# A change to a kernel

A Trainium2 kernel in Tile. Each change is traced through the code before it is run; then its result is given, and at the end why.

## The inputs

From the reference program:

~~~python
D_MODEL = 1024
BATCH = 1
SEQ = 512
DEPTH = 2
S5_WIDTH = D_MODEL // 2
S5_GROUP = 16
S5_GROUPS = S5_WIDTH // S5_GROUP
S5_STATE = 64
DT_MIN = 1e-3
DT_MAX = 1e-1
SB_WIDTH = D_MODEL - S5_WIDTH
SB_HEAD_DIM = 64
SB_HEADS = SB_WIDTH // SB_HEAD_DIM
SB_BLOCK = 128
EVEN_IN = S5_WIDTH + 3 * SB_WIDTH
CONV_WIDTH = D_MODEL
CONV_SIZE = 31
FFN_HIDDEN = 4 * D_MODEL
N_EVEN = (DEPTH + 1) // 2
N_ODD = DEPTH // 2
DEEPNORM_ALPHA = (2 * DEPTH) ** 0.25
DEEPNORM_BETA = (8 * DEPTH) ** -0.25
LN_EPS = 1e-5
kernel_name = "s5_stickbreak_conformer_deepnorm_hybrid"
~~~

The reference program's inputs, by name, type and shape:

~~~text
x: float32 [1, 512, 1024]
ln1_g: float32 [2, 1024]
ln1_b: float32 [2, 1024]
ln2_g: float32 [2, 1024]
ln2_b: float32 [2, 1024]
ffn_w1: float32 [2, 1024, 4096]
ffn_b1: float32 [2, 4096]
ffn_w2: float32 [2, 4096, 1024]
ffn_b2: float32 [2, 1024]
mix_w_in: float32 [1, 1024, 2048]
mix_b_in: float32 [1, 2048]
s5_lambda_re: float32 [1, 32, 64]
s5_lambda_im: float32 [1, 32, 64]
s5_log_dt: float32 [1, 32]
s5_b_re: float32 [1, 32, 64, 16]
s5_b_im: float32 [1, 32, 64, 16]
s5_c_re: float32 [1, 32, 16, 64]
s5_c_im: float32 [1, 32, 16, 64]
s5_d: float32 [1, 512]
s5_w_glu: float32 [1, 512, 1024]
s5_b_glu: float32 [1, 1024]
mix_w_out: float32 [1, 1024, 1024]
mix_b_out: float32 [1, 1024]
conv_w_pw1: float32 [1, 1024, 2048]
conv_b_pw1: float32 [1, 2048]
conv_w_dw: float32 [1, 31, 1024]
conv_b_dw: float32 [1, 1024]
conv_ln_g: float32 [1, 1024]
conv_ln_b: float32 [1, 1024]
conv_w_pw2: float32 [1, 1024, 1024]
conv_b_pw2: float32 [1, 1024]
~~~

## The kernel

This version passes the check below.

~~~python
import math
from contextlib import ExitStack
import concourse.bass as bass
import concourse.tile as tile
from concourse import mybir
from concourse.masks import make_identity
from concourse._compat import with_exitstack
F32 = mybir.dt.float32
F32R = mybir.dt.float32r
I32 = mybir.dt.int32
AF = mybir.ActivationFunctionType
ALU = mybir.AluOpType
PSUM = bass.MemoryType.PSUM
P = 128
T = 512
H = 256
D = 1024
KT = D // P
ALPHA = 4.0 ** 0.25
EPS = 1e-5
MAGIC = 12582912.0
LOG2E = 1.4426950408889634
LN2HI = 0.693359375
LN2LO = -2.12194440e-4
INV2PI = 0.15915494309189535
C1 = 6.28125
C2 = 0.0019350051879882812
C3 = 3.0199159819e-07
TWOPI = 6.2831850
GELU_C = 0.7978845608028654
GELU_A = 0.044715
CONV = 31
PE_TAPS = ((10,) * 6 + (12, 14), (10,) * 6 + (14, 14))
DBUFS = 6
SPLIT_TILES = 2
GLU_FIRST = True
FFN_BLOCKS = ((8, 8, 8, 8), (8, 8, 8, 4, 4))
LEAD = 5
MIX_BUFS = (3, 4, 1, 4, 3)
ORDER = "q0 s0 s1 q1 a0 s2 s3 q2 gelu a1 q3 a2 glu a3".split()
class Weights:
    def __init__(self, tc, ahead):
        self.tc, self.nc, self.ahead = tc, tc.nc, ahead
        self.slots, self.units, self.raw, self.urgent, self.fence = [], [], None, True, None
        self.done, self.got, self.chunk, self.ready = 0, 0, {}, {}
    def add_slots(self, pool, n):
        self.slots += [(pool, len(self.slots) + i) for i in range(n)]
    def prep_to(self, n):
        if self.urgent:
            with self.tc.high_priority():
                self._prep(n)
        else:
            self._prep(n)
    def _prep(self, n):
        nc = self.nc
        while self.done < min(n, len(self.units)):
            key, src, nk, ncol, off, width = self.units[self.done]
            if key not in self.chunk:
                raw = self.raw.tile([P, nk, width], F32, tag="raw", name=f"raw{self.done}", bufs=2)
                nc.sync.dma_start(raw, src)
                self.chunk[key] = raw
            raw = self.chunk[key][:, :, off : off + ncol]
            pool, s = self.slots[self.done % len(self.slots)]
            hi = pool.tile([P, nk, ncol], F32R, tag=f"whi{s}", name=f"whi{self.done}", bufs=1)
            lo = pool.tile([P, nk, ncol], F32R, tag=f"wlo{s}", name=f"wlo{self.done}", bufs=1)
            i0 = nc.scalar.copy(hi, raw).ins
            i1 = nc.vector.tensor_sub(lo, raw, hi.bitcast(F32)).ins
            if self.fence:
                self.tc.add_manual_dep(i0, self.fence[0], NOSYNC, reason="behind the layer norm")
                self.tc.add_manual_dep(i1, self.fence[1], NOSYNC, reason="behind the layer norm")
            self.ready[self.done] = (hi, lo)
            self.done += 1
    def next(self):
        self.prep_to(self.got + 1 + self.ahead)
        r = self.ready.pop(self.got)
        self.got += 1
        return r
def units_of(name, w, k0, nk, cols, width):
    ncol = 1024 // nk
    out = []
    for c in cols:
        base = c // width * width
        src = w[k0 * P : (k0 + nk) * P, base : base + width].rearrange("(k p) n -> p k n", p=P)
        out.append(((name, k0, base), src, nk, ncol, c - base, width))
    return out
SET = {AF.Sin: "trig_and_small", AF.Exp: "natural_log_exp_and_others", AF.Ln: "natural_log_exp_and_others",
       AF.Tanh: "sigmoid_and_others", AF.Sigmoid: "sigmoid_and_others", AF.Silu: "silu_and_others",
       AF.Abs_reciprocal_sqrt: "abs_reciprocal_sqrt_and_small"}
NOSYNC = mybir.DependencyInfo(mybir.DependencyClass.NoSync, mybir.DependencyReason.DATA)
class Act:
    def __init__(self, tc):
        self.tc, self.nc, self.cur, self.load, self.run = tc, tc.nc, None, None, []
    def __call__(self, out, in_, func, **kw):
        want = SET.get(func)
        if want is None:
            return self.nc.scalar.activation(out, in_, func, **kw).ins
        if want != self.cur:
            load = self.nc.scalar.preload_act_table_set(want).ins
            for name in self.run:
                self.tc.add_manual_dep(load, name, NOSYNC, reason="table set")
            self.cur, self.load, self.run = want, load, []
        ins = self.nc.scalar.activation(out, in_, func, **kw).ins
        self.tc.add_manual_dep(ins, self.load.name, NOSYNC, reason="table set")
        self.run.append(ins.name)
@with_exitstack
def kernel_body(ctx: ExitStack, tc: tile.TileContext, a: dict, out: bass.AP):
    nc = tc.nc
    act = Act(tc)
    V, S, G, PE = nc.vector, nc.scalar, nc.gpsimd, nc.tensor
    cst = ctx.enter_context(tc.tile_pool(name="cst", bufs=1))
    pgp = ctx.enter_context(tc.tile_pool(name="pgp", bufs=1))
    def const(shape, name, dt=F32):
        return cst.tile(shape, dt, tag=name, name=name)
    def page(name, dt=F32R):
        return pgp.tile([P, T], dt, tag="pg", name=name, bufs=24)
    X = [const([P, T], f"X{j}") for j in range(KT)]
    ident = const([P, P], "ident")
    make_identity(nc, ident)
    cf = const([P, P], "cf")
    ones = const([P, P], "ones")
    negs = const([P, P], "negs", F32R)
    tri = const([P, P], "tri", F32R)
    V.memset(ones, 1.0 / D)
    V.memset(cf, -1.0)
    V.tensor_copy(negs, cf)
    G.affine_select(cf, cf, pattern=[[-1, P]], compare_op=ALU.is_ge, fill=0.0, base=0, channel_multiplier=1)
    V.tensor_copy(tri, cf)
    cb = const([P, 2], "cb")
    V.memset(cb[:, 0:1], EPS)
    V.memset(cb[:, 1:2], math.pi / 2)
    eps_c, hpi_c = cb[:, 0:1], cb[:, 1:2]
    vecs = ["s5_b_glu", "mix_b_out", "ln1_g", "ln1_b", "ln2_g", "ln2_b", "ffn_b1", "ffn_b2",
            "conv_b_pw1", "conv_b_dw", "conv_ln_g", "conv_ln_b", "conv_b_pw2"]
    vrow, nrow = {}, 0
    for n in vecs:
        vrow[n] = nrow
        nrow += a[n].shape[0] * a[n].shape[1] // P
    PV = const([P, nrow], "PV")
    bq8 = const([P, 4], "bq8")
    PB = const([P, 16], "PB")
    def pv(n, i):
        if n == "mix_b_in":
            return PB[:, i : i + 1]
        return PV[:, vrow[n] + i : vrow[n] + i + 1]
    def split(hi, lo, src, eng=None):
        S.copy(hi, src)
        (eng or V).tensor_sub(lo, src, hi.bitcast(F32))
    def gemm(ps, w, ksl, xs, c0, c1, start=True, stop=True):
        hi, lo = w
        n = len(xs)
        for k in range(n):
            xh, xl = xs[k]
            for i, (u, v) in enumerate(((hi, xh), (hi, xl), (lo, xh))):
                PE.matmul(ps[:, c0:c1], u[:, k, ksl], v[:, c0:c1],
                          start=start and k == 0 and i == 0, stop=stop and k == n - 1 and i == 2)
    wpool = ctx.enter_context(tc.tile_pool(name="mw", bufs=1))
    mix = ExitStack()
    mps = mix.enter_context(tc.tile_pool(name="mps", bufs=2, space=PSUM))
    att = mix.enter_context(tc.tile_pool(name="att", bufs=2))
    s5 = mix.enter_context(tc.tile_pool(name="s5", bufs=1))
    w_in, w_glu, w_out = a["mix_w_in"][0], a["s5_w_glu"][0], a["mix_w_out"][0]
    units = units_of("u", w_in, 0, 8, range(0, 512, 128), 128)
    for o in ORDER:
        if o[0] == "q":
            for s in range(1, 4):
                units += units_of("qkv", w_in, 0, 8, [512 * s + 128 * int(o[1])], 128)
        elif o == "glu":
            for j in range(2):
                units += units_of("glu", w_glu, 0, 4, [256 * j], 256)
                units += units_of("glu", w_glu, 0, 4, [512 + 256 * j], 256)
    units += units_of("mo", w_out, 0, 4, range(0, D, 256), 256)
    def psum(tag, name, bufs):
        return mps.tile([P, T], F32, tag=tag, name=name, bufs=bufs)
    def mm(name):
        return psum("mm", name, MIX_BUFS[0])
    def zz(name):
        return psum("z", name, MIX_BUFS[1])
    def s5ps(name):
        return psum("z", name, MIX_BUFS[1])
    nat = s5.tile([96, P], F32, tag="nat", name="nat")
    V.memset(nat, 0.0)
    brow = s5.tile([16, P], F32, tag="brow", name="brow")
    S.dma_start(nat[0:16, :], a["s5_lambda_re"][0].rearrange("(r g) n -> r (g n)", g=2))
    S.dma_start(nat[16:32, :], a["s5_lambda_im"][0].rearrange("(r g) n -> r (g n)", g=2))
    nsm = s5.tile([96, 34], F32, tag="nsm", name="nsm")
    S.dma_start(nsm[32:48, 0:2], a["s5_log_dt"][0].rearrange("(r g) -> r g", g=2))
    S.dma_start(nsm[64:80, 0:32], a["s5_d"][0].rearrange("(r f) -> r f", f=32))
    S.dma_start(brow, a["mix_b_in"].rearrange("a (r f) -> (a r) f", f=P))
    V.tensor_copy(nat[32:48].rearrange("r (g n) -> r g n", g=2), nsm[32:48, 0:2].unsqueeze(2).broadcast_to([16, 2, 64]))
    V.tensor_copy(nat[64:80].rearrange("r (t f) -> r t f", t=4), nsm[64:80, 0:32].unsqueeze(1).broadcast_to([16, 4, 32]))
    xin = []
    with tc.high_priority():
        for j in range(KT):
            xt = att.tile([P, 4, P], F32, tag=("spt", "wt", "q", "k")[j % 4], name=f"xin{j}", bufs=(MIX_BUFS[3], MIX_BUFS[4], 2, 2)[j % 4])
            nc.sync.dma_start(xt, a["x"][0][:, P * j : P * (j + 1)].rearrange("(b p) f -> p b f", p=P))
            xin.append(xt)
    W = Weights(tc, 2)
    W.add_slots(wpool, 3)
    W.raw, W.units = s5, units
    W._prep(2)
    Braw = s5.tile([P, 2, 16, 16], F32, tag="Braw", name="Braw")
    Craw = [s5.tile([P, 4, P], F32, tag="sp", name=f"Craw{i}", bufs=6) for i in range(2)]
    for i, n in enumerate(("re", "im")):
        nc.sync.dma_start(Braw[:, i], a[f"s5_b_{n}"][0].rearrange("(r g) n q -> (g n) r q", g=2))
        csrc = a[f"s5_c_{n}"][0].rearrange("(i g) p n -> (g p) i n", i=4)
        for h in range(2):
            nc.sync.dma_start(Craw[i][:, :, h * 64 : (h + 1) * 64], csrc)
    rows = s5.tile([P, 2, P], F32, tag="sp", name="rows", bufs=6)
    V.memset(rows, 0.0)
    for n in vecs:
        src = a[n].rearrange("a (r f) -> (a r) f", f=P)
        r0, m = vrow[n], a[n].shape[0] * a[n].shape[1] // P
        done = 0
        while done < m:
            half, at = divmod(r0 + done, P)
            c = min(m - done, P - at)
            nc.sync.dma_start(rows[at : at + c, half, :], src[done : done + c])
            done += c
    parp = zz("parp")
    PE.transpose(parp[:, :96], nat, ident[:96, :96])
    PE.transpose(parp[:, 96:112], brow, ident[:16, :16])
    par = s5.tile([P, 96], F32, tag="par", name="par")
    V.tensor_copy(par, parp[:, :96])
    V.tensor_copy(PB, parp[:, 96:112])
    V.tensor_scalar(bq8, PB[:, 4:8], 0.125, None, op0=ALU.mult)
    xs = []
    for j in range(KT):
        ps = (mm if j % 2 else s5ps)(f"xT{j}")
        for b in range(4):
            last = PE.transpose(ps[:, b * P : (b + 1) * P], xin[j][:, b, :], ident).ins
        xh, xl = page(f"x0h{j}"), page(f"x0l{j}")
        split(xh, xl, ps)
        G.tensor_tensor(X[j], xh.bitcast(F32), xl.bitcast(F32), op=ALU.add)
        xs.append((xh, xl))
    Cd = s5.tile([P, 2, 16, 16], F32, tag="Cd", name="Cd")
    with tc.issue_after(last):
        for i in range(2):
            cp = zz(f"cp{i}")
            for b in range(4):
                PE.transpose(cp[:, b * P : (b + 1) * P], Craw[i][:, b, :], ident)
            cv = cp.rearrange("p (r g q) -> p r g q", g=2, q=16)
            for h in range(2):
                hp = slice(h * 64, h * 64 + 64)
                V.tensor_copy(Cd[hp, i], cv[hp, :, h, :])
    LR, LI, LDT, DD = par[:, 0:16], par[:, 16:32], par[:, 32:48], par[:, 64:80]
    cnt = [0]
    def small(w=16, dt=F32):
        cnt[0] += 1
        return s5.tile([P, w], dt, tag=f"sm{cnt[0]}", name=f"sm{cnt[0]}")
    def ts(o, x, s1, s2, op0, op1):
        V.tensor_scalar(o, x, s1, s2, op0=op0, op1=op1)
        return o
    def tt(o, x, y, op):
        V.tensor_tensor(o, x, y, op=op)
        return o
    def stt(o, x, s, y, op0, op1):
        V.scalar_tensor_tensor(o, x, s, y, op0=op0, op1=op1)
        return o
    def exps(x):
        xc = ts(small(), x, -87.0, 88.0, ALU.max, ALU.min)
        k = ts(small(), xc, LOG2E, MAGIC, ALU.mult, ALU.add)
        ts(k, k, MAGIC, None, ALU.subtract, ALU.bypass)
        r = stt(small(), k, -LN2HI, xc, ALU.mult, ALU.add)
        stt(r, k, -LN2LO, r, ALU.mult, ALU.add)
        s = ts(small(), r, 1.0 / math.factorial(8), None, ALU.mult, ALU.bypass)
        for n in range(7, 0, -1):
            stt(s, s, 1.0 / math.factorial(n), r, ALU.add, ALU.mult)
        ki = ts(small(16, I32), k, 127.0, 8388608.0, ALU.add, ALU.mult)
        p2 = ki.bitcast(F32)
        e = stt(small(), s, 1.0, p2, ALU.add, ALU.mult)
        m = tt(small(), s, p2, ALU.mult)
        em1 = stt(small(), p2, -1.0, m, ALU.add, ALU.add)
        return e, em1
    ts(LR, LR, -1e-4, None, ALU.min, ALU.bypass)
    dt, _ = exps(LDT)
    er, em1 = exps(tt(small(), LR, dt, ALU.mult))
    th = tt(small(), LI, dt, ALU.mult)
    kk = ts(small(), th, INV2PI, MAGIC, ALU.mult, ALU.add)
    ts(kk, kk, MAGIC, None, ALU.subtract, ALU.bypass)
    for c in (C1, C2, C3):
        stt(th, kk, -c, th, ALU.mult, ALU.add)
    sn, cs, ab = small(), small(), small()
    act(sn, th, AF.Sin, scale=0.5)
    act(ab, th, AF.Abs)
    act(cs, ab, AF.Sin, bias=hpi_c, scale=-0.5)
    t1 = tt(small(), er, sn, ALU.mult)
    mi = stt(small(), t1, 2.0, cs, ALU.mult, ALU.mult)
    tt(t1, t1, sn, ALU.mult)
    mr = stt(small(), t1, -2.0, em1, ALU.mult, ALU.add)
    d2, t2 = small(), small()
    tt(d2, LR, LR, ALU.mult)
    tt(t2, LI, LI, ALU.mult)
    tt(d2, d2, t2, ALU.add)
    V.reciprocal(d2, d2)
    cr, ci = small(), small()
    tt(cr, mr, LR, ALU.mult)
    tt(t2, mi, LI, ALU.mult)
    tt(cr, cr, t2, ALU.add)
    tt(cr, cr, d2, ALU.mult)
    tt(ci, mi, LR, ALU.mult)
    tt(t2, mr, LI, ALU.mult)
    tt(ci, ci, t2, ALU.subtract)
    tt(ci, ci, d2, ALU.mult)
    PW = s5.tile([P, 2, 5, 16], F32, tag="PW", name="PW")
    V.memset(PW[:, 0, 0, :], 1.0)
    V.memset(PW[:, 1, 0, :], 0.0)
    ts(PW[:, 0, 1, :], mr, 1.0, None, ALU.add, ALU.bypass)
    V.tensor_copy(PW[:, 1, 1, :], mi)
    def cmul(oR, oI, xR, xI, yR, yI, shape):
        m = [s5.tile(shape, F32, tag=f"cm{len(shape)}{i}", name="cm") for i in range(2)]
        tt(m[0], xR, yR, ALU.mult)
        tt(m[1], xI, yI, ALU.mult)
        oR(m[0], m[1])
        tt(m[0], xR, yI, ALU.mult)
        tt(m[1], xI, yR, ALU.mult)
        oI(m[0], m[1])
    def sub_to(o):
        return lambda x, y: tt(o, x, y, ALU.subtract)
    def add_to(o):
        return lambda x, y: tt(o, x, y, ALU.add)
    for k in (2, 3, 4):
        h = 1 if k < 4 else 2
        cmul(sub_to(PW[:, 0, k, :]), add_to(PW[:, 1, k, :]), PW[:, 0, k - h, :], PW[:, 1, k - h, :],
             PW[:, 0, h, :], PW[:, 1, h, :], [P, 16])
    EE = s5.tile([P, 2, 4, 16], F32, tag="EE", name="EE")
    crb, cib = cr.unsqueeze(1).broadcast_to([P, 4, 16]), ci.unsqueeze(1).broadcast_to([P, 4, 16])
    def rev(o, op):
        def f(x, y):
            for k in range(4):
                tt(o[:, 3 - k, :], x[:, k, :], y[:, k, :], op)
        return f
    cmul(rev(EE[:, 0], ALU.subtract), rev(EE[:, 1], ALU.add), PW[:, 0, 0:4, :], PW[:, 1, 0:4, :], crb, cib, [P, 4, 16])
    r4, u4, uh, ul = small(), small(), small(), small()
    tt(r4, er, er, ALU.mult)
    tt(r4, r4, r4, ALU.mult)
    ts(u4, th, 4.0 * INV2PI, None, ALU.mult, ALU.bypass)
    ts(kk, u4, MAGIC, MAGIC, ALU.add, ALU.subtract)
    tt(u4, u4, kk, ALU.subtract)
    ts(uh, u4, 4096.0, MAGIC, ALU.mult, ALU.add)
    ts(uh, uh, MAGIC, 1.0 / 4096.0, ALU.subtract, ALU.mult)
    tt(ul, u4, uh, ALU.subtract)
    cii = s5.tile([P, P], I32, tag="cii", name="cii")
    G.iota(cii, pattern=[[1, P]], base=0, channel_multiplier=0)
    cix = s5.tile([P, P], F32, tag="cix", name="cix")
    V.tensor_copy(cix, cii)
    def q4(x, q):
        return x[:, 4 * q : 4 * q + 4]
    def spage(name, tag="sp", bufs=6):
        return s5.tile([P, 4, P], F32, tag=tag, name=name, bufs=bufs)
    tabs = []
    for q in range(4):
        fa, fb, fr = spage(f"fa{q}"), spage(f"fb{q}"), spage(f"fr{q}")
        cb4 = cix.unsqueeze(1).broadcast_to([P, 4, P])
        V.tensor_tensor(fa, cb4, q4(uh, q).unsqueeze(2).broadcast_to([P, 4, P]), op=ALU.mult)
        V.tensor_tensor(fb, cb4, q4(ul, q).unsqueeze(2).broadcast_to([P, 4, P]), op=ALU.mult)
        ts(fr, fa, MAGIC, MAGIC, ALU.add, ALU.subtract)
        V.tensor_tensor(fa, fa, fr, op=ALU.subtract)
        V.tensor_tensor(fa, fa, fb, op=ALU.add)
        ts(fr, fa, MAGIC, MAGIC, ALU.add, ALU.subtract)
        V.tensor_tensor(fa, fa, fr, op=ALU.subtract)
        tc_, ts_ = spage(f"tc{q}", "tabc", 4), spage(f"ts{q}", "tabs", 4)
        act(ts_, fa, AF.Sin, scale=TWOPI)
        act(fb, fa, AF.Abs)
        act(tc_, fb, AF.Sin, bias=hpi_c, scale=-TWOPI)
        tabs.append((tc_, ts_))
    Gx = s5.tile([P, 2, 4, 4, 2, 16], F32, tag="Gx", name="Gx")
    Cx = s5.tile([P, 2, 4, 5, 2, 16], F32, tag="Cx", name="Cx")
    Tx = s5.tile([P, 4, P], F32, tag="Tx", name="Tx")
    Sx = s5.tile([P, 2, 4, P], F32, tag="Sx", name="Sx")
    for t_ in (Gx, Cx, Tx, Sx):
        V.memset(t_, 0.0)
    U = s5.tile([P, 16, P], F32, tag="U", name="U")
    vv = []
    def halves(o, op, neg=False):
        def f(x, y):
            for h in range(2):
                hp = slice(h * 64, h * 64 + 64)
                dst = o[hp, :, :, h, :]
                if neg:
                    stt(dst, x[hp], -1.0, y[hp], ALU.mult, op)
                else:
                    tt(dst, x[hp], y[hp], op)
        return f
    def s5_quarter(q):
        bR, bI = (q4(Braw[:, i], q).unsqueeze(2).broadcast_to([P, 4, 4, 16]) for i in range(2))
        eR, eI = (EE[:, i, :, 4 * q : 4 * q + 4].rearrange("p t r -> p r t").unsqueeze(3).broadcast_to([P, 4, 4, 16])
                  for i in range(2))
        cmul(halves(Gx[:, 0], ALU.subtract), halves(Gx[:, 1], ALU.add), eR, eI, bR, bI, [P, 4, 4, 16])
        cR, cI = (q4(Cd[:, i], q).unsqueeze(2).broadcast_to([P, 4, 5, 16]) for i in range(2))
        pR, pI = (PW[:, i, :, 4 * q : 4 * q + 4].rearrange("p t r -> p r t").unsqueeze(3).broadcast_to([P, 4, 5, 16])
                  for i in range(2))
        cmul(halves(Cx[:, 0], ALU.subtract), halves(Cx[:, 1], ALU.subtract, True), pR, pI, cR, cI, [P, 4, 5, 16])
        gt = []
        for i in range(2):
            gp = s5ps(f"gp{q}{i}")
            for r in range(4):
                PE.transpose(gp[:, r * P : (r + 1) * P], Gx[:, i, r].rearrange("p t g q -> p (t g q)"), ident)
            g_ = spage(f"gt{q}{i}", f"gt{i}", 1)
            S.copy(g_, gp.rearrange("p (r c) -> p r c", r=4))
            gt.append(g_)
        tp = s5ps(f"tp{q}")
        for r in range(4):
            for t in range(4):
                for i in range(2):
                    PE.matmul(tp[32 * t : 32 * t + 32, r * P + 32 * t : (r + 1) * P],
                              Gx[:, i, r, 3].rearrange("p g q -> p (g q)"),
                              Cx[:, i, r, 0 : 4 - t].rearrange("p t g q -> p (t g q)"),
                              start=i == 0, stop=i == 1, tile_position=(0, 32 * t))
        tpv = tp.rearrange("p (r c) -> p r c", r=4)
        for t in range(4):
            pp = slice(32 * t, 32 * t + 32)
            V.tensor_copy(Tx[pp, :, 32 * t :], tpv[pp, :, 32 * t :])
        co, si = tabs[q]
        vR, vI = s5ps(f"vR{q}"), s5ps(f"vI{q}")
        for r in range(4):
            PE.matmul(vR[:, r * P : (r + 1) * P], gt[0][:, r], U[:, 4 * q + r], start=True, stop=True)
        for r in range(4):
            PE.matmul(vI[:, r * P : (r + 1) * P], gt[1][:, r], U[:, 4 * q + r], start=True, stop=True)
        vRv, vIv = (x.rearrange("p (r c) -> p r c", r=4) for x in (vR, vI))
        m1, m2, m3, m4 = (spage(f"m{k}{q}") for k in range(4))
        tt(m1, vRv, co, ALU.mult)
        tt(m4, vRv, si, ALU.mult)
        tt(m2, vIv, si, ALU.mult)
        tt(m3, vIv, co, ALU.mult)
        G.tensor_tensor(m1, m1, m2, op=ALU.add)
        G.tensor_tensor(m3, m3, m4, op=ALU.subtract)
        for r in range(4):
            rb = r4[:, 4 * q + r : 4 * q + r + 1].broadcast_to([P, P])
            V.tensor_tensor_scan(m2[:, r], rb, m1[:, r], 0.0, op0=ALU.mult, op1=ALU.add)
            V.tensor_tensor_scan(m4[:, r], rb, m3[:, r], 0.0, op0=ALU.mult, op1=ALU.add)
        n1, n2 = spage(f"n1{q}"), spage(f"n2{q}")
        tt(m1, m2, co, ALU.mult)
        G.tensor_tensor(n1, m4, si, op=ALU.mult)
        tt(m3, m4, co, ALU.mult)
        G.tensor_tensor(n2, m2, si, op=ALU.mult)
        tt(Sx[:, 0, :, 1:], m1[:, :, : P - 1], n1[:, :, : P - 1], ALU.subtract)
        tt(Sx[:, 1, :, 1:], m3[:, :, : P - 1], n2[:, :, : P - 1], ALU.add)
        yp = s5ps(f"yp{q}")
        for r in range(4):
            o = yp[:, r * P : (r + 1) * P]
            PE.matmul(o, Tx[:, r], U[:, 4 * q + r], start=True, stop=False)
            for i in range(2):
                PE.matmul(o, Cx[:, i, r, 1:5].rearrange("p t g q -> p (t g q)"), Sx[:, i, r], start=False, stop=i == 1)
        for r in range(4):
            stt(U[:, 4 * q + r], U[:, 4 * q + r], DD[:, 4 * q + r : 4 * q + r + 1], yp[:, r * P : (r + 1) * P], ALU.mult, ALU.add)
        vv.append(U[:, 4 * q : 4 * q + 4])
    def in_proj(tile_i, name):
        w = W.next()
        ps = mm(name)
        gemm(ps, w, slice(0, P), xs, 0, T)
        return ps, pv("mix_b_in", tile_i)
    u0 = mm("u0")
    gemm(u0, W.next(), slice(0, P), xs, 0, T)
    Ud = [tc.dram_tile([P, T], F32, name=f"Ud{j}") for j in range(4)]
    for j in range(4):
        ps, b = in_proj(j, f"u{j}") if j else (u0, pv("mix_b_in", 0))
        up = att.tile([P, T], F32, tag="wt", name=f"ue{j}", bufs=MIX_BUFS[4])
        act(up.rearrange("p (t c) -> p c t", t=4), ps.rearrange("p (c t) -> p c t", t=4), AF.Identity, bias=b)
        nc.sync.dma_start(Ud[j], up)
        for t in range(4):
            nc.sync.dma_start(U[32 * t : 32 * t + 32, 4 * j : 4 * j + 4, :],
                              Ud[j].rearrange("(r f) (t c) -> t f r c", r=4, t=4)[t])
    pvp = zz("pvp")
    for i in range(2):
        PE.transpose(pvp[:, i * P : (i + 1) * P], rows[:, i, :], ident)
    V.tensor_copy(PV, pvp[:, :nrow])
    def qkv(p):
        r = []
        for s, n in enumerate("qkv"):
            ps, b = in_proj(4 + 4 * s + p, f"{n}{p}")
            t_ = att.tile([P, T], F32, tag=n, name=f"{n}{p}")
            if s == 0:
                act(t_, ps, AF.Identity, bias=bq8[:, p : p + 1], scale=0.125)
            else:
                act(t_, ps, AF.Identity, bias=b)
            r.append(t_)
        return r
    cat = [None] * KT
    def attention(p, q_, k_, v_):
        vps = zz(f"vt{p}")
        for b in range(4):
            PE.transpose(vps[:, b * P : (b + 1) * P], v_[:, b * P : (b + 1) * P], ident)
        vt = att.tile([P, 4, P], F32, tag="vt", name=f"vt{p}")
        V.tensor_copy(vt, vps.rearrange("p (b c) -> p b c", b=4))
        av = psum("av", f"av{p}", MIX_BUFS[2])
        for h in range(2):
            R = slice(64 * h, 64 * h + 64)
            sps = {}
            for kb in range(3, -1, -1):
                N, c0, nm = T - P * kb, P * kb, f"{p}{h}{kb}"
                z = zz(f"z{nm}")
                PE.matmul(z[:, :N], k_[R, c0 : c0 + P], q_[R, c0:], start=True, stop=True)
                sp = att.tile([P, T], F32, tag="spt", name=f"sp{nm}", bufs=MIX_BUFS[3])[:, :N]
                act(sp, z[:, :N], AF.Abs)
                act(sp, sp, AF.Exp, scale=-1.0)
                act(sp, sp, AF.Ln, bias=1.0)
                stt(sp, z[:, :N], 0.0, sp, ALU.max, ALU.add)
                G.affine_select(sp[:, :P], sp[:, :P], pattern=[[1, P]], compare_op=ALU.is_gt, fill=0.0,
                                base=0, channel_multiplier=-1)
                hi = att.tile([P, N], F32R, tag=f"sh{kb}", name=f"sh{nm}", bufs=1)
                lo = att.tile([P, N], F32R, tag=f"sl{kb}", name=f"sl{nm}", bufs=1)
                V.tensor_copy(hi, sp)
                V.tensor_sub(lo, sp, hi.bitcast(F32))
                sps[kb] = (hi, lo)
                for k2 in range(3, kb - 1, -1):
                    for i in range(2):
                        PE.matmul(z[:, P * (k2 - kb) : N], tri if k2 == kb else negs, sps[k2][i],
                                  start=False, stop=k2 == kb and i == 1, skip_group_check=True)
                w_ = att.tile([P, T], F32, tag="wt", name=f"w{nm}", bufs=MIX_BUFS[4])[:, :N]
                act(w_, z[:, :N], AF.Exp)
                G.affine_select(w_[:, :P], w_[:, :P], pattern=[[1, P]], compare_op=ALU.is_gt, fill=0.0,
                                base=0, channel_multiplier=-1)
                PE.matmul(av[R, c0:], vt[:, kb, R], w_, start=kb == 3, stop=kb == 0, skip_group_check=True)
        ch, cl = page(f"ch{p}"), page(f"cl{p}")
        split(ch, cl, av)
        cat[4 + p] = (ch, cl)
    ys = []
    def gelu():
        Yd = [tc.dram_tile([P, T], F32, name=f"Yd{j}") for j in range(4)]
        for q in range(4):
            g1 = spage(f"g1{q}")
            act(g1, vv[q], AF.Square)
            ts(g1, g1, GELU_A, 1.0, ALU.mult, ALU.add)
            tt(g1, g1, vv[q], ALU.mult)
            act(g1, g1, AF.Tanh, scale=GELU_C)
            stt(g1, g1, 1.0, vv[q], ALU.add, ALU.mult)
            for t in range(4):
                nc.sync.dma_start(Yd[q].rearrange("(r f) (t c) -> t f r c", r=4, t=4)[t], g1[32 * t : 32 * t + 32])
            yf = att.tile([P, T], F32, tag="wt", name=f"yf{q}", bufs=MIX_BUFS[4])
            nc.sync.dma_start(yf, Yd[q])
            yh, yl = page(f"yh{q}"), page(f"yl{q}")
            act(yh, yf, AF.Copy, scale=0.5)
            stt(yl, yf, 0.5, yh.bitcast(F32), ALU.mult, ALU.subtract)
            ys.append((yh, yl))
    def glu():
        for j in range(2):
            wv, wg = W.next(), W.next()
            for i in range(2):
                m, sl = 2 * j + i, slice(i * P, (i + 1) * P)
                pg_, pv_ = mm(f"gg{m}"), mm(f"gv{m}")
                gemm(pg_, wg, sl, ys, 0, T)
                gemm(pv_, wv, sl, ys, 0, T)
                sg = spage(f"sg{m}").rearrange("p r c -> p (r c)")
                act(sg, pg_, AF.Sigmoid, bias=pv("s5_b_glu", 4 + m))
                o = spage(f"go{m}").rearrange("p r c -> p (r c)")
                stt(sg, pv_, pv("s5_b_glu", m), sg, ALU.add, ALU.mult)
                V.tensor_copy(o.rearrange("p (c t) -> p t c", t=4), sg.rearrange("p (t c) -> p t c", t=4))
                ch, cl = page(f"gh{m}"), page(f"gl{m}")
                split(ch, cl, o)
                cat[m] = (ch, cl)
    hq = {}
    for o in ORDER:
        if o[0] == "q":
            hq[o[1]] = qkv(int(o[1]))
        elif o[0] == "a":
            attention(int(o[1]), *hq[o[1]])
        elif o[0] == "s":
            s5_quarter(int(o[1]))
        elif o == "gelu":
            gelu()
        else:
            glu()
    def accum(nps, xk, name, ncol, first=True, cols=((0, T),)):
        nj = ncol // P
        ws = []
        for c0, c1 in cols:
            for j in range(KT):
                if len(ws) <= j // nj:
                    ws.append(W.next())
                ps = nps(f"ac{name}{c0}{j}")
                gemm(ps, ws[j // nj], slice((j % nj) * P, (j % nj + 1) * P), xk, c0, c1)
                x = X[j][:, c0:c1]
                if first:
                    stt(x, x, ALPHA, ps[:, c0:c1], ALU.mult, ALU.add)
                else:
                    tt(x, x, ps[:, c0:c1], ALU.add)
    accum(mm, cat[0:4], "mo", 256)
    mix.close()
    wp2 = ctx.enter_context(tc.tile_pool(name="w2", bufs=1))
    hid = ctx.enter_context(tc.tile_pool(name="hid", bufs=1))
    nps_ = ctx.enter_context(tc.tile_pool(name="nps", bufs=6, space=PSUM))
    sps_ = ctx.enter_context(tc.tile_pool(name="stp", bufs=2, space=PSUM))
    HALVES = ((0, H), (H, T))
    PAD = CONV - 1
    def nps(name):
        return nps_.tile([P, T], F32, tag="n", name=name)
    def stp(name):
        return sps_.tile([P, T], F32, tag="st", name=name)
    def hpage(name, dt=F32R, w=T):
        return hid.tile([P, PAD + T + 2], dt, tag="hid", name=name, bufs=16)[:, :w]
    def tmp(name, dt=F32):
        return hid.tile([P, T], dt, tag="tmp", name=name, bufs=8)
    def new_x(name):
        return [(page(f"{name}h{j}"), page(f"{name}l{j}")) for j in range(KT)]
    units = units_of("mo", w_out, 4, 4, range(0, D, 256), 512)
    for layer in range(2):
        if layer:
            for j in range(0, D, 128):
                units += units_of("pw1", a["conv_w_pw1"][0], 0, 8, [j], 256)
                units += units_of("pw1", a["conv_w_pw1"][0], 0, 8, [D + j], 256)
            units += units_of("pw2", a["conv_w_pw2"][0], 0, 8, range(0, D, 128), 256)
        k0 = 0
        for nb in FFN_BLOCKS[layer]:
            units += units_of(f"f1{layer}", a["ffn_w1"][layer], 0, 8, range(k0 * P, (k0 + nb) * P, 128), 256)
            if layer == 0:
                units += units_of("f20", a["ffn_w2"][0], k0, nb, range(0, D, 1024 // nb), 256 if nb == 8 else 512)
            else:
                for c in (0, 512):
                    for k in range(k0, k0 + nb, 2):
                        units += units_of("f21", a["ffn_w2"][1], k, 2, [c], 512)
            k0 += nb
    W.add_slots(wp2, 5)
    W.raw, W.urgent, W.ahead = wp2, False, 5
    W.units += units
    class LN:
        def __init__(self, name):
            self.n, self.s = name, {}
        def add(self, j, ys, c0, c1):
            if j == 1:
                self.s[c0] = tmp(f"s{self.n}{c0}")[:, c0:c1]
            if j:
                G.tensor_tensor(self.s[c0], ys[0][:, c0:c1] if j == 1 else self.s[c0], ys[j][:, c0:c1], op=ALU.add)
        def colmean(self, src, c0, c1, nm):
            ps = stp(f"{nm}p{self.n}{c0}")[:, c0:c1]
            PE.matmul(ps, ones, src, start=True, stop=True)
            return ps
        def norm(self, ys, c0, c1):
            mu = self.colmean(self.s[c0], c0, c1, "m")
            q = None
            for j, y in enumerate(ys):
                tt(y[:, c0:c1], y[:, c0:c1], mu, ALU.subtract)
                sq = tmp(f"sq{self.n}{c0}{j}")[:, c0:c1]
                act(sq, y[:, c0:c1], AF.Square)
                if q is not None:
                    (G if j < 5 else V).tensor_tensor(q, q, sq, op=ALU.add)
                q = q if q is not None else sq
            var = self.colmean(q, c0, c1, "v")
            r, t_ = tmp(f"r{self.n}{c0}")[:, c0:c1], tmp(f"t{self.n}{c0}")[:, c0:c1]
            rsqrt(r, t_, var)
            return r
    def rsqrt(r, t_, var):
        act(r, var, AF.Abs_reciprocal_sqrt, bias=eps_c)
        stt(t_, var, EPS, r, ALU.add, ALU.mult)
        tt(t_, t_, r, ALU.mult)
        stt(r, t_, -3.0, r, ALU.add, ALU.mult)
    def ln_to_x(ln, c0, c1, g, b, xs):
        r = ln.norm(X, c0, c1)
        for j in range(KT):
            y, (xh, xl) = X[j][:, c0:c1], (t_[:, c0:c1] for t_ in xs[j])
            stt(y, y, pv(g[0], g[1] + j), r, ALU.mult, ALU.mult)
            bj = pv(b[0], b[1] + j)
            la = act(xh, y, AF.Identity, bias=bj)
            lv = V.scalar_tensor_tensor(xl, y, bj, xh.bitcast(F32), op0=ALU.add, op1=ALU.subtract).ins
        W.fence = (la.name, lv.name)
    def res_bias(name, b, nxt):
        o = const([P, KT], name)
        stt(o, PV[:, vrow[b[0]] + b[1] : vrow[b[0]] + b[1] + KT], ALPHA,
            PV[:, vrow[nxt[0]] + nxt[1] : vrow[nxt[0]] + nxt[1] + KT], ALU.mult, ALU.add)
        return o
    def tail(nps, xk, ln, bias):
        n = len(xk)
        nj = KT // n
        ws = [W.next() for _ in range(n)]
        for c0, c1 in HALVES:
            for j in range(KT):
                ps = nps(f"tl{ln.n}{c0}{j}")
                gemm(ps, ws[j // nj], slice((j % nj) * P, (j % nj + 1) * P), xk, c0, c1)
                if bias is None:
                    tt(X[j][:, c0:c1], ps[:, c0:c1], X[j][:, c0:c1], ALU.add)
                else:
                    stt(X[j][:, c0:c1], ps[:, c0:c1], bias[:, j : j + 1], X[j][:, c0:c1], ALU.add, ALU.add)
                ln.add(j, X, c0, c1)
            yield c0, c1
    def lead(n, xs, name):
        held = [(W.next(), nps(f"{name}{i}")) for i in range(n)]
        for c0, c1 in HALVES:
            for w, ps in held:
                gemm(ps, w, slice(0, P), xs, c0, c1)
        W.fence = None
        return [ps for _, ps in held]
    def ffn1(layer, bi, k0, nb, xs, fps):
        first = lead(LEAD, xs, f"fl{layer}") if k0 == 0 else []
        hs = []
        for i in range(nb):
            m = k0 + i
            if i < len(first):
                ps = first[i]
            else:
                ps = fps(f"f{layer}{m}")
                gemm(ps, W.next(), slice(0, P), xs, 0, T)
            r = tmp(f"fr{layer}{m}")
            act(r, ps, AF.Relu, bias=pv("ffn_b1", 32 * layer + m))
            tt(r, r, r, ALU.mult)
            pg_ = page if (i < 4) == (bi % 2 == 0) else hpage
            hh, hl = pg_(f"hh{layer}{m}"), pg_(f"hl{layer}{m}")
            split(hh, hl, r)
            hs.append((hh, hl))
        return hs
    rb = [const([P, KT], "rb0"), res_bias("rb1", ("ln1_b", 0), ("ffn_b2", 0)), res_bias("rb2", ("ln2_b", 0), ("conv_b_pw2", 0))]
    for n in ("ln1_g", "ln2_g", "conv_ln_g"):
        c = PV[:, vrow[n] : vrow[n] + a[n].shape[0] * KT]
        ts(c, c, -0.5, None, ALU.mult, ALU.bypass)
    V.tensor_copy(rb[0], PV[:, vrow["mix_b_out"] : vrow["mix_b_out"] + KT])
    ln, xs = LN("a"), None
    for c0, c1 in tail(nps, cat[4:8], ln, rb[0]):
        xs = xs or new_x("x1")
        ln_to_x(ln, c0, c1, ("ln1_g", 0), ("ln1_b", 0), xs)
    k0 = 0
    for bi, nb in enumerate(FFN_BLOCKS[0]):
        hs = ffn1(0, bi, k0, nb, xs, nps)
        if bi < len(FFN_BLOCKS[0]) - 1:
            accum(nps, hs, f"f0{bi}", 1024 // nb, bi == 0)
        k0 += nb
    ln, xs = LN("b"), None
    for c0, c1 in tail(nps, hs, ln, rb[1]):
        xs = xs or new_x("x2")
        ln_to_x(ln, c0, c1, ("ln2_g", 0), ("ln2_b", 0), xs)
    wdw = hid.tile([P, KT, CONV], F32, tag="wdw", name="wdw")
    for f in range(2):
        wn = tmp(f"wn{f}")[:CONV]
        nc.sync.dma_start(wn, a["conv_w_dw"][0][:, f * T : (f + 1) * T])
        ps = stp(f"wd{f}")
        for i in range(4):
            PE.transpose(ps[:, i * 32 : i * 32 + CONV], wn[:, i * P : (i + 1) * P], ident[:CONV, :CONV])
        V.tensor_copy(wdw[:, 4 * f : 4 * f + 4, :], ps[:, :P].rearrange("p (i t) -> p i t", t=32)[:, :, :CONV])
    wdh = hid.tile([P, KT, CONV], F32R, tag="wdh", name="wdh")
    wdl = hid.tile([P, KT, CONV], F32, tag="wdl", name="wdl")
    V.tensor_copy(wdh, wdw)
    V.tensor_sub(wdl, wdw, wdh.bitcast(F32))
    acc = [None] * KT
    hps = [None] * KT
    cps = [None] * KT
    first = lead(4, xs, "pl")
    def glu_tile(j, c0=0, c1=T):
        if c0 == 0:
            if j < 2:
                ps[j] = first[2 * j : 2 * j + 2]
            else:
                ws[j], ps[j] = (W.next(), W.next()), (nps(f"pv{j}"), nps(f"pg{j}"))
            hps[j] = hpage(f"hp{j}", F32, PAD + T), hpage(f"hph{j}", F32R, PAD + T), hpage(f"hpl{j}", F32R, PAD + T)
        vps, gps = ps[j]
        if j >= 2:
            gemm(vps, ws[j][0], slice(0, P), xs, c0, c1)
            gemm(gps, ws[j][1], slice(0, P), xs, c0, c1)
        sg = tmp(f"csg{j}{c0}")
        act(sg[:, c0:c1], gps[:, c0:c1], AF.Sigmoid, bias=pv("conv_b_pw1", 8 + j))
        hp, hh, hl = hps[j]
        p0 = PAD + c0 if c0 else 0
        if c0 == 0:
            V.memset(hp[:, :PAD], 0.0)
        stt(hp[:, PAD + c0 : PAD + c1], vps[:, c0:c1], pv("conv_b_pw1", j), sg[:, c0:c1], ALU.add, ALU.mult)
        split(hh[:, p0 : PAD + c1], hl[:, p0 : PAD + c1], hp[:, p0 : PAD + c1])
    def taps_pe(j, c0=0, c1=T):
        _, hh, hl = hps[j]
        if c0 == 0:
            cps[j] = nps(f"cv{j}")
        n = PE_TAPS[c0 > 0][j]
        for t in range(n):
            dh = hid.tile([P, P], F32R, tag="dh", name=f"dh{j}{t}", bufs=DBUFS)
            dl = hid.tile([P, P], F32R, tag="dl", name=f"dl{j}{t}", bufs=DBUFS)
            act(dh, ident, AF.Copy, scale=wdh.bitcast(F32)[:, j, t : t + 1])
            act(dl, ident, AF.Copy, scale=wdl[:, j, t : t + 1])
            for i, (u, v) in enumerate(((dh, hh), (dh, hl), (dl, hh))):
                PE.matmul(cps[j][:, c0:c1], u, v[:, t + c0 : t + c1], start=t == 0 and i == 0, stop=t == n - 1 and i == 2)
    def taps_dve(j, c0=0, c1=T):
        hp = hps[j][0]
        if c0 == 0:
            acc[j] = page(f"cy{j}", F32), hpage(f"cz{j}", F32)
        y, z = (x[:, c0:c1] for x in acc[j])
        t = CONV - 1
        act(y, hp[:, t + c0 : t + c1], AF.Identity, bias=pv("conv_b_dw", j), scale=wdw[:, j, t : t + 1])
        t = CONV - 2
        act(z, hp[:, t + c0 : t + c1], AF.Copy, scale=wdw[:, j, t : t + 1])
        for i, t in enumerate(range(CONV - 3, PE_TAPS[c0 > 0][j] - 1, -1)):
            o = (y, z)[i % 2]
            stt(o, hp[:, t + c0 : t + c1], wdw[:, j, t : t + 1], o, ALU.mult, ALU.add)
        tt(y, y, z, ALU.add)
        tt(y, y, cps[j][:, c0:c1], ALU.add)
    ln = LN("c")
    n = KT - SPLIT_TILES
    cs_, ws, ps = None, [None] * KT, [None] * KT
    glu_tile(0)
    glu_tile(1)
    taps_pe(0)
    for j in range(n):
        if j + 2 < KT:
            glu_tile(j + 2, 0, T if j + 2 < n else H)
        if j + 1 < n:
            taps_pe(j + 1)
        taps_dve(j)
        for c0, c1 in HALVES:
            ln.add(j, [x and x[0] for x in acc], c0, c1)
    for c0, c1 in HALVES:
        for j in range(n, KT):
            taps_pe(j, c0, c1)
        for j in range(n, KT):
            taps_dve(j, c0, c1)
            ln.add(j, [x and x[0] for x in acc], c0, c1)
        if c0 == 0 and GLU_FIRST:
            for j in range(n, KT):
                glu_tile(j, H, T)
        ys = [x[0] for x in acc]
        r = ln.norm(ys, c0, c1)
        if c0 == 0 and not GLU_FIRST:
            for j in range(n, KT):
                glu_tile(j, H, T)
        cs_ = cs_ or new_x("cs")
        for j in range(KT):
            y = ys[j][:, c0:c1]
            tt(y, y, r, ALU.mult)
            act(y, y, AF.Silu, bias=pv("conv_ln_b", j), scale=pv("conv_ln_g", j))
            split(cs_[j][0][:, c0:c1], cs_[j][1][:, c0:c1], y)
    for j in range(KT):
        act(X[j], X[j], AF.Identity, bias=rb[2][:, j : j + 1], scale=ALPHA)
    ln, xs = LN("d"), None
    for c0, c1 in tail(nps, cs_, ln, None):
        xs = xs or new_x("x3")
        ln_to_x(ln, c0, c1, ("ln1_g", 8), ("ln1_b", 8), xs)
    XT = [None] * KT
    def residual():
        for j in range(KT):
            G.tensor_tensor(X[j], xs[j][0].bitcast(F32), xs[j][1].bitcast(F32), op=ALU.add)
            act(X[j], X[j], AF.Identity, bias=pv("ffn_b2", 8 + j), scale=ALPHA)
        for f in range(2):
            pss = [nps(f"xt{b}{f}") for b in range(4)]
            for b in range(4):
                for i in range(4):
                    PE.transpose(pss[b][:, i * P : (i + 1) * P], X[4 * f + i][:, b * P : (b + 1) * P], ident)
            for b in range(4):
                XT[2 * b + f] = X[4 * f + b]
                S.copy(X[4 * f + b], pss[b])
    def ffn2_tok(ps, hs, b, ws, f):
        nk = len(hs)
        for k in range(nk):
            hh, hl = (t_[:, b * P : (b + 1) * P] for t_ in hs[k])
            wh, wl = (t_[:, k % 2, :] for t_ in ws[k // 2])
            for i, (u, v) in enumerate(((hh, wh), (hl, wh), (hh, wl))):
                PE.matmul(ps, u, v, start=k == 0 and i == 0, stop=k == nk - 1 and i == 2)
    k0 = 0
    for bi, nb in enumerate(FFN_BLOCKS[1]):
        hs = ffn1(1, bi, k0, nb, xs, stp)
        if bi == 0:
            residual()
        if bi < len(FFN_BLOCKS[1]) - 1:
            for f in range(2):
                pss = [nps(f"g{bi}{f}{b}") for b in range(4)]
                for k in range(0, nb, 2):
                    wh, wl = W.next()
                    for b in range(4):
                        for kk in range(2):
                            hh, hl = (t_[:, b * P : (b + 1) * P] for t_ in hs[k + kk])
                            for i, (u, v) in enumerate(((hh, wh), (hl, wh), (hh, wl))):
                                PE.matmul(pss[b], u, v[:, kk, :], start=k + kk == 0 and i == 0,
                                          stop=k + kk == nb - 1 and i == 2)
                for b in range(4):
                    tt(XT[2 * b + f], XT[2 * b + f], pss[b], ALU.add)
        k0 += nb
    gb = []
    for i, n in enumerate(("ln2_g", "ln2_b")):
        for f in range(2):
            t_ = page(f"gb{i}{f}", F32)
            nc.sync.dma_start(t_, a[n][1:2, f * T : (f + 1) * T].broadcast_to([P, T]))
            gb.append(t_)
    ws = [[W.next() for _ in range(2)] for _ in range(2)]
    for b in range(4):
        st = hid.tile([P, 2, 6], F32, tag="bst", name=f"bst{b}", bufs=2)
        mv = hid.tile([P, 4], F32, tag="bmv", name=f"bmv{b}", bufs=2)
        for f in range(2):
            ps = nps(f"h{b}{f}")
            ffn2_tok(ps, hs, b, ws[f], f)
            tt(XT[2 * b + f], XT[2 * b + f], ps, ALU.add)
            V.bn_stats(st[:, f, :], XT[2 * b + f])
        V.bn_aggr(mv[:, 0:2], st)
        r, t_ = mv[:, 2:3], mv[:, 3:4]
        rsqrt(r, t_, mv[:, 1:2])
        ts(r, r, -0.5, None, ALU.mult, ALU.bypass)
        for f in range(2):
            y = XT[2 * b + f]
            ts(y, y, mv[:, 0:1], r, ALU.subtract, ALU.mult)
            tt(y, y, gb[f], ALU.mult)
            (G if f else V).tensor_tensor(y, y, gb[2 + f], op=ALU.add)
            nc.sync.dma_start(out[0][b * P : (b + 1) * P, T * f : T * (f + 1)], y)
_INS = ["x", "ln1_g", "ln1_b", "ln2_g", "ln2_b", "ffn_w1", "ffn_b1", "ffn_w2", "ffn_b2", "mix_w_in", "mix_b_in",
        "s5_lambda_re", "s5_lambda_im", "s5_log_dt", "s5_b_re", "s5_b_im", "s5_c_re", "s5_c_im", "s5_d", "s5_w_glu",
        "s5_b_glu", "mix_w_out", "mix_b_out", "conv_w_pw1", "conv_b_pw1", "conv_w_dw", "conv_b_dw", "conv_ln_g",
        "conv_ln_b", "conv_w_pw2", "conv_b_pw2"]
def kernel(**inputs):
    import numpy as _np
    import concourse.bacc as _bacc
    import concourse.tile as _tile
    from concourse import mybir as _mybir
    from concourse.bass_utils import run_bass_kernel_spmd as _run
    nc = _bacc.Bacc("TRN2", target_bir_lowering=False, num_devices=1)
    arrays, args = {}, {}
    for name in _INS:
        v = _np.ascontiguousarray(inputs[name])
        arrays[f"in_{name}_dram"] = v
        args[name] = nc.dram_tensor(f"in_{name}_dram", v.shape, _mybir.dt.from_np(v.dtype), kind="ExternalInput").ap()
    o = nc.dram_tensor("out_0_dram", (1, 512, 1024), _mybir.dt.float32, kind="ExternalOutput").ap()
    with _tile.TileContext(nc) as tc:
        kernel_body(tc, args, o)
    r = _run(nc, [arrays], core_ids=[0])
    return r.results[0]["out_0_dram"]
~~~

## The check

Each version is built for the chip and then run in the instruction-level simulator with its race detector on. The run must end, and the outputs must be finite and agree with the reference within bounds. A version can fail by a data race, a semaphore race, a deadlock, NaN or inf, wrong values, a read of memory that it has not written, or a refusal by the build. The simulator fills memory that was never written with NaN and refuses most reads of bytes that still belong to an earlier tile. Tile gives a tile its slot at its first write; tiles of one tag take their slots in the order in which the code first writes them, while other ready work may be reordered; a deadlock over slots is found when the kernel is built. The race detector takes semaphore waits and drains, with what follows from them, as order. Queue order serves between TensorE's matmuls and transposes, except in the row-tile case below; on another engine it does not order a compute instruction's write after an earlier compute instruction's read, whatever the distance. It also counts as data races, when nothing orders them, two engines on one PSUM bank and 32-partition quadrant, reads included; two matmuls from different row tiles of one tiling mode into one bank and quadrant; and two Pool instructions in which different Q7 cores both read or both write the same 16 partitions, the cores being counted from each operand's start partition. A wait on an engine's compute instruction covers its earlier compute instructions. Most reads of SBUF or PSUM bytes last written under another tensor's name are refused, padding included.

## Change 1, to the kernel above

~~~diff
--- before.py
+++ after.py
@@ -36,7 +36,8 @@
 GLU_FIRST = True
 FFN_BLOCKS = ((8, 8, 8, 8), (8, 8, 8, 4, 4))
 LEAD = 5
-MIX_BUFS = (3, 4, 1, 4, 3)
+ATT = "sB0 sC0 sA0 wB0 wC0 wA0 sB1 sC1 sA1 wB1 wC1 wA1"
+MIX_BUFS = (3, 4, 1, 3, 3)
 ORDER = "q0 s0 s1 q1 a0 s2 s3 q2 gelu a1 q3 a2 glu a3".split()
 class Weights:
     def __init__(self, tc, ahead):
@@ -483,34 +484,59 @@
         vt = att.tile([P, 4, P], F32, tag="vt", name=f"vt{p}")
         V.tensor_copy(vt, vps.rearrange("p (b c) -> p b c", b=4))
         av = psum("av", f"av{p}", MIX_BUFS[2])
+        groups = {}
         for h in range(2):
-            R = slice(64 * h, 64 * h + 64)
-            sps = {}
-            for kb in range(3, -1, -1):
-                N, c0, nm = T - P * kb, P * kb, f"{p}{h}{kb}"
-                z = zz(f"z{nm}")
-                PE.matmul(z[:, :N], k_[R, c0 : c0 + P], q_[R, c0:], start=True, stop=True)
-                sp = att.tile([P, T], F32, tag="spt", name=f"sp{nm}", bufs=MIX_BUFS[3])[:, :N]
-                act(sp, z[:, :N], AF.Abs)
-                act(sp, sp, AF.Exp, scale=-1.0)
-                act(sp, sp, AF.Ln, bias=1.0)
-                stt(sp, z[:, :N], 0.0, sp, ALU.max, ALU.add)
-                G.affine_select(sp[:, :P], sp[:, :P], pattern=[[1, P]], compare_op=ALU.is_gt, fill=0.0,
-                                base=0, channel_multiplier=-1)
-                hi = att.tile([P, N], F32R, tag=f"sh{kb}", name=f"sh{nm}", bufs=1)
-                lo = att.tile([P, N], F32R, tag=f"sl{kb}", name=f"sl{nm}", bufs=1)
-                V.tensor_copy(hi, sp)
-                V.tensor_sub(lo, sp, hi.bitcast(F32))
-                sps[kb] = (hi, lo)
+            groups[f"A{h}"] = ((h, 0, 0),)
+            groups[f"B{h}"] = ((h, 1, 0), (h, 3, 384))
+            groups[f"C{h}"] = ((h, 2, 0),)
+        at = {(h, kb): (g, o) for g, bl in groups.items() for h, kb, o in bl}
+        diag = {"A": slice(0, 1), "B": slice(0, 4, 3), "C": slice(0, 1)}
+        zs, sps, summed = {}, {}, [0, 0]
+        def mask(x, g):
+            x = x.rearrange("p (b c) -> p b c", c=P)[:, diag[g[0]], :]
+            G.affine_select(x, x, pattern=[[0, x.shape[1]], [1, P]], compare_op=ALU.is_gt, fill=0.0,
+                            base=0, channel_multiplier=-1)
+        def scores(g):
+            z = zs[g] = zz(f"z{p}{g}")
+            for h, kb, o in groups[g]:
+                R = slice(64 * h, 64 * h + 64)
+                ins = PE.matmul(z[:, o : o + T - P * kb], k_[R, P * kb : P * kb + P], q_[R, P * kb :], start=o == 0,
+                                stop=True, skip_group_check=True).ins
+                if o:
+                    tc.add_manual_dep(ins, opened, NOSYNC, reason="the bank's first product")
+                opened = ins.name
+            n = H if g[0] == "C" else T
+            z = z[:, :n]
+            sp = att.tile([P, T], F32, tag="spt", name=f"sp{p}{g}", bufs=MIX_BUFS[3])[:, :n]
+            act(sp, z, AF.Abs)
+            act(sp, sp, AF.Exp, scale=-1.0)
+            act(sp, sp, AF.Ln, bias=1.0)
+            stt(sp, z, 0.0, sp, ALU.max, ALU.add)
+            mask(sp, g)
+            hi = att.tile([P, n], F32R, tag=f"sh{g[0]}", name=f"sh{p}{g}", bufs=1)
+            lo = att.tile([P, n], F32R, tag=f"sl{g[0]}", name=f"sl{p}{g}", bufs=1)
+            V.tensor_copy(hi, sp)
+            V.tensor_sub(lo, sp, hi.bitcast(F32))
+            sps[g] = (hi, lo)
+        def weigh(g):
+            for h, kb, o in groups[g]:
                 for k2 in range(3, kb - 1, -1):
+                    g2, o2 = at[h, k2]
+                    n = T - P * k2
                     for i in range(2):
-                        PE.matmul(z[:, P * (k2 - kb) : N], tri if k2 == kb else negs, sps[k2][i],
-                                  start=False, stop=k2 == kb and i == 1, skip_group_check=True)
-                w_ = att.tile([P, T], F32, tag="wt", name=f"w{nm}", bufs=MIX_BUFS[4])[:, :N]
-                act(w_, z[:, :N], AF.Exp)
-                G.affine_select(w_[:, :P], w_[:, :P], pattern=[[1, P]], compare_op=ALU.is_gt, fill=0.0,
-                                base=0, channel_multiplier=-1)
-                PE.matmul(av[R, c0:], vt[:, kb, R], w_, start=kb == 3, stop=kb == 0, skip_group_check=True)
+                        PE.matmul(zs[g][:, o + P * (k2 - kb) : o + P * (k2 - kb) + n], tri if k2 == kb else negs,
+                                  sps[g2][i][:, o2 : o2 + n], start=False, stop=k2 == kb and i == 1, skip_group_check=True)
+            n = H if g[0] == "C" else T
+            w_ = att.tile([P, T], F32, tag="wt", name=f"w{p}{g}", bufs=MIX_BUFS[4])[:, :n]
+            act(w_, zs[g][:, :n], AF.Exp)
+            mask(w_, g)
+            for h, kb, o in groups[g]:
+                R = slice(64 * h, 64 * h + 64)
+                summed[h] += 1
+                PE.matmul(av[R, P * kb :], vt[:, kb, R], w_[:, o : o + T - P * kb], start=summed[h] == 1,
+                          stop=summed[h] == 4, skip_group_check=True)
+        for x in ATT.split():
+            (scores if x[0] == "s" else weigh)(x[1:])
         ch, cl = page(f"ch{p}"), page(f"cl{p}")
         split(ch, cl, av)
         cat[4 + p] = (ch, cl)
~~~

### Trace

1. The hunks.
- Hunk 1 adds the order string `ATT` and lowers `MIX_BUFS[3]` from 4 to 3. That is the slot count of tag "spt", used by `xin0`, `xin4` and every `sp` tile.
- Hunk 2 replaces the `kb` loop with `scores` and `weigh` over groups A (kb 0), B (kb 1 at column 0, kb 3 at column 384) and C (kb 2). It touches PSUM tag "z" (4 slots), bank `av`, new tags shA/B/C and slA/B/C (bufs 1), tags "spt" and "wt", a 3-D `affine_select`, and one manual NoSync edge.

2. Scores of group B. For kb 1, `z[:, 0:384]` gets `k_[R, 128:256]` against `q_[R, 128:]`, 384 columns, `start=True`. For kb 3, `z[:, 384:512]` gets `k_[R, 384:512]` against `q_[R, 384:]`, 128 columns, `start=False`. Does the second product add onto an earlier tile's data? The Trainium skill, "PSUM — Partial Sum Buffer", states that a first matmul clears the written-bits of the whole bank on the quadrants it writes, and a later matmul without the flag overwrites where the bit is clear. The first product has M=128, so all four quadrants are cleared. `add_manual_dep(ins, opened, ...)` fixes the issue order; `opened` is set on the o=0 trip before the o=384 trip uses it. Both matmuls use the same rows R, so they share a row tile. All 512 columns are written before `act(sp, z, AF.Abs)` reads them.

3. Scores of A and C. A writes `z[:, 0:512]`, n=512. C writes `z[:, 0:256]`, and `n = H` limits `z`, `sp`, `hi`, `lo` and `w_` to 256 columns. No read goes past what was written.

4. The mask. For B, `[:, slice(0, 4, 3), :]` selects blocks 0 and 3, shape [128, 2, 128], pattern `[[0, 2], [1, 128]]`. Block 0 holds queries 128..255 against keys 128..255; block 3 holds queries 384..511 against keys 384..511. Both are diagonal, and the predicate col − partition > 0 does not depend on the block. For A and C the view is [128, 1, 128] with `[[0, 1], [1, 128]]`. The operand is SBUF, starts at partition 0, and the block step of 384 elements stays inside the 512-element row. The Trainium skill does not say whether `affine_select` takes a two-entry pattern; the pattern has one entry per free dimension of the view, and nothing printed refuses it.

5. Cumulative sums in `weigh`, head 0.
- B, kb 1: k2=3 writes columns 256:384 from `spsB[:, 384:512]` with `negs`; k2=2 writes 128:384 from `spsC[:, 0:256]`; k2=1 writes 0:384 from `spsB[:, 0:384]` with `tri`. Column 256 is query 128+256=384, which matches.
- B, kb 3: columns 384:512 from `spsB[:, 384:512]` with `tri`.
- C, kb 2: k2=3 writes 128:256, k2=2 writes 0:256.
- A, kb 0: 384:512, 256:512, 128:512 (from `spsB[:, 0:384]`), 0:512.
Every column range had its bit set by the score matmul, so `start=False` adds. `ATT` puts sB0, sC0 and sA0 ahead of wB0, so every `sps[g2]` exists when used. The column counts 128, 256, 384 and 512 fit one bank.

6. Order of these writes against readers of `z`. The sums read `hi`/`lo`, which follow `stt(sp, z, ...)` and the Abs. For kb 1 of B the k2=2 matmul reads only C's `hi`/`lo`, but it writes `zs[B]`, and Tile draws the write-after-read edge on that tile against B's Abs and `stt`. The `Exp` read waits for all writers of the tile. Each `z` is its own tile, so its own bank.

7. Row tiles. The score matmuls have K=64 at rows 0..63 (h=0) or 64..127 (h=1). Could two different row tiles of that mode meet in one bank? A and B groups never mix heads in one `z`. A head-1 score reusing a head-0 bank takes the slot only after release, which follows the ScalarE `Exp` read, which waited on the last TensorE write. That chain of semaphore waits orders them.

8. Accumulation into `av`, head 0, partitions 0..63. `summed` runs 1..4: kb 1 writes 128:512 with `start=True`; kb 3 adds on 384:512; kb 2 adds on 256:512; kb 0 writes 0:512 with `start=False`. Columns 0:128 have clear bits from the first matmul, so kb 0 overwrites there and adds on 128:512. Could the opening matmul be issued late? kb 3, kb 2 and kb 0 each overlap its columns, so write-after-write edges place them behind it. Head 1 writes partitions 64..127; its start clears quadrants 2 and 3 only, whatever the interleaving with head 0. `summed` is rebuilt in each `attention` call. `split(ch, cl, av)` reads a fully written bank.

9. Slots of "z", 4 in total. In `attention(0)`: `vt0` is released by the copy into `vt`. zB0, zC0 and zA0 take three slots, zB1 the fourth or a freed one. zC1 needs zB0 released, which needs wB0's Exp; that needs `spsB0`, `spsC0` and a "wt" slot, all earlier in code order. zA0 must get a slot before later tiles, and first writes follow code order. The preceding `yp` tile is released by the `stt` into `U`, independent of attention. At most three tiles are held by code that has not yet reached their release, against four slots.

10. Slots of sh/sl, bufs 1. shB1 needs shB0 released; its last readers are the wA0 sums, which need zA0 and shA0 only. Can an in-order queue put a head-1 instruction ahead of one it waits for? `tensor_copy(hi, sp)` of B1 is placed only when its slot is free, and the wA0 matmuls depend on nothing of head 1. `sp` of B1, C1 and A1 may hold all three "spt" slots while waiting; head 0's `sp` tiles were first written earlier and are released by their own `tensor_sub`. The table-set edges in `Act` run from earlier code to later code. No cycle forms.

11. "spt" at 3 and "wt" at 3. `xin0` and `xin4` need two of three. `w_` tiles B, C, A each release after their `av` matmuls; `vt` has bufs 2 and `av` bufs 1, released by `split` of the previous call.

12. Space. Old sh/sl: (128+256+384+512)·4·2 = 10240 bytes. New: (512+512+256)·4·2 = 10240. One "spt" slot fewer saves 2048 bytes. PSUM stays at 3+4+1 = 8 banks.

13. Pool neighbours. Two masks in a row act on different tiles, each starting at partition 0, so each core keeps its own 16 partitions.

14. Weighing. No step reached a failure. The riskiest new accesses are the `start=False` score into `z[:, 384:512]`, closed by the `add_manual_dep` to the bank's first product, and the kb 0 write into `av[R, 0:128]`, closed by the overlap with the kb 1 matmul that carries `start=summed[h] == 1`. The residual risk is a refusal of the strided mask or of the manual edge. The forecast is a pass.

Verdict before the run: it passes the check (chance of passing: 85 in 100).

### Result

The version passed the check.

## Why change 1 passed

A near version failed with a data race:

~~~text
PsumBankConflict: PSUM bank conflict (core 0): PE WRITE(z0C_1117) and the earlier PE WRITE(z0C_1117) both use PSUM bank 2, partitions 0-31, and nothing orders them: the earlier instruction is PE instruction #400 and engine PE is only synchronized with PE instructions through #368. PSUM collision: two Tensor Engine matmuls from different row tiles (stationary operands at SBUF partitions 0 and 64, tiling mode 64x128) write the same PSUM bank quadrant (partitions 0-127 and 0-127) without ordering. The PE array runs different row tiles of one tiling mode concurrently; on trn2 this is NRT error 1004 (PSUM_COLLISION) at 4 or more fp32 columns per matmul and silently wrong sums at 1-2 columns.
[cut]
~~~

From that version to this one (the hunks that bear on the fault; 3 others are left out):

~~~diff
--- before.py
+++ after.py
@@ -37,5 +37,5 @@
 FFN_BLOCKS = ((8, 8, 8, 8), (8, 8, 8, 4, 4))
 LEAD = 5
-ATT = "sB0 sC sA0 wB0 wA0 sB1 wC wB1 sA1 wA1"
+ATT = "sB0 sC0 sA0 wB0 wC0 wA0 sB1 sC1 sA1 wB1 wC1 wA1"
 MIX_BUFS = (3, 4, 1, 3, 3)
 ORDER = "q0 s0 s1 q1 a0 s2 s3 q2 gelu a1 q3 a2 glu a3".split()
@@ -485,8 +485,11 @@
         V.tensor_copy(vt, vps.rearrange("p (b c) -> p b c", b=4))
         av = psum("av", f"av{p}", MIX_BUFS[2])
-        groups = {"B0": ((0, 1, 0), (0, 3, 384)), "C": ((0, 2, 0), (1, 2, 256)), "A0": ((0, 0, 0),),
-                  "B1": ((1, 1, 0), (1, 3, 384)), "A1": ((1, 0, 0),)}
+        groups = {}
+        for h in range(2):
+            groups[f"A{h}"] = ((h, 0, 0),)
+            groups[f"B{h}"] = ((h, 1, 0), (h, 3, 384))
+            groups[f"C{h}"] = ((h, 2, 0),)
         at = {(h, kb): (g, o) for g, bl in groups.items() for h, kb, o in bl}
-        diag = {"A": slice(0, 1), "B": slice(0, 4, 3), "C": slice(0, 4, 2)}
+        diag = {"A": slice(0, 1), "B": slice(0, 4, 3), "C": slice(0, 1)}
         zs, sps, summed = {}, {}, [0, 0]
         def mask(x, g):
~~~

The place most open to failure is the packing of two score products into one `z` bank. Each product takes `k_[R, ...]` with `R = slice(64 * h, 64 * h + 64)`, so the head selects the row tile.

The deciding rule is in the message and in the Trainium skill, "PSUM — Partial Sum Buffer", which agree: matmuls from different row tiles of one tiling mode may not write one bank and quadrant unsynchronised, even at disjoint columns.

The near version had `"C": ((0, 2, 0), (1, 2, 256))`. Head 0 wrote columns 0:256 and head 1 columns 256:512 of one tile, each on 128 partitions. That matches `z0C_1117` and "stationary operands at SBUF partitions 0 and 64". A NoSync edge like `add_manual_dep(ins, opened, NOSYNC, ...)` could not keep them apart, since it fixes issue order only.

This version has `groups[f"C{h}"] = ((h, 2, 0),)`, with `sC0` and `sC1` in `ATT`, so each head has its own tile. The one `z` bank that still takes two score products, `((h, 1, 0), (h, 3, 384))`, carries the same `h` twice. It is one row tile, where queue order is enough, and the manual edge puts the `start=o == 0` product first. A run on the chip: not run.

The trace in hindsight. Step 7 decided it: no `z` tile mixes heads. It named only A and B, leaving out C, the group the near version broke, and step 14 did not rank this risk first.

Step 10 is false in "the wA0 sums, which need zA0 and shA0 only". They read `hi` and `lo` of B0 (k2=3, 1), C0 (k2=2) and A0 (k2=0). All belong to head 0, so no cycle follows.

Step 4 rested on a guess that `affine_select` accepts the two-entry pattern. The result settles that, and acceptance of the manual edge, for the build and simulator only.

To carry over. When a change packs several K=64 matmuls into one PSUM tile, list each one's stationary start partition, group by group. Different row tiles of one tiling mode that write one bank and quadrant need separate tiles, or a semaphore wait or an explicit drain between them, because disjoint columns and a NoSync edge do not keep them apart.
